# Value projection of the memory tokens regrouped into full-bank accumulators, with a reduced-precision centring matmul and a later attention stage

A Trainium2 kernel in Tile, reviewed for correctness before it was run.

## The reference

~~~python
import math
import jax, jax.numpy as jnp
from jax import lax
import numpy as np
D_MODEL = 2048
BATCH = 1
SEQ = 256
DEPTH = 2
DEC_BATCH = 1
DEC_SEQ = 64
PAST_LEN = 512
CHUNK = 64
N_A_LAYERS = DEPTH // 2
N_B_LAYERS = DEPTH - N_A_LAYERS
HEAD_DIM = 128
D_MIX = D_MODEL
D_MEM = D_MIX // 4
N_MEM_HEADS = D_MEM // HEAD_DIM
D_MAIN = D_MIX - D_MEM
N_SB_HEADS = D_MAIN // HEAD_DIM
CONV_W = 3
N_MEM = 256
D_FF = 4 * D_MODEL
Q_BLOCK = 128
K_BLOCK = 128
ALPHA = (2.0 * DEPTH) ** 0.25
BETA = (8.0 * DEPTH) ** -0.25
LN_EPS = 1e-5
kernel_name = 'yoco_shortconv_stickbreak_step'
def layer_norm(x, g, b):
    xf = x.astype(jnp.float32)
    mu = jnp.mean(xf, axis=-1, keepdims=True)
    var = jnp.mean(jnp.square(xf - mu), axis=-1, keepdims=True)
    y = (xf - mu) * lax.rsqrt(var + LN_EPS) * g.astype(jnp.float32) + b.astype(jnp.float32)
    return y.astype(x.dtype)
def short_conv(u, w, prev):
    T = u.shape[1]
    up = jnp.concatenate([prev, u], axis=1)
    y = up[:, 0:T] * w[:, 0]
    for j in range(1, CONV_W):
        y = y + up[:, j:j + T] * w[:, j]
    return y, up[:, -(CONV_W - 1):]
def mem_attend(q, mk, mv):
    s = jnp.einsum('bthd,bmhd->bhtm', q, mk).astype(jnp.float32) / math.sqrt(HEAD_DIM)
    p = jax.nn.softmax(s, axis=-1).astype(mv.dtype)
    return jnp.einsum('bhtm,bmhd->bthd', p, mv)
def stick_breaking(q, k, v, q_start):
    B, Tq, H, Dh = q.shape
    Tk = k.shape[1]
    qb = Q_BLOCK if Tq % Q_BLOCK == 0 else Tq
    nq = Tq // qb
    nk = -(-Tk // K_BLOCK)
    pad = nk * K_BLOCK - Tk
    k = jnp.pad(k, ((0, 0), (0, pad), (0, 0), (0, 0)))
    v = jnp.pad(v, ((0, 0), (0, pad), (0, 0), (0, 0)))
    kb = k.reshape(B, nk, K_BLOCK, H, Dh).transpose(1, 0, 2, 3, 4)
    vb = v.reshape(B, nk, K_BLOCK, H, Dh).transpose(1, 0, 2, 3, 4)
    k_pos = jnp.arange(nk * K_BLOCK, dtype=jnp.int32).reshape(nk, K_BLOCK)
    qs = q.reshape(B, nq, qb, H, Dh).transpose(1, 0, 2, 3, 4)
    q_pos = (q_start + jnp.arange(Tq, dtype=jnp.int32)).reshape(nq, qb)
    scale = 1.0 / math.sqrt(Dh)
    def q_block(args):
        qi, qp = args
        def k_step(carry, kargs):
            acc, out = carry
            ki, vi, kp = kargs
            z = jnp.einsum('bqhd,bkhd->bhqk', qi, ki).astype(jnp.float32) * scale
            valid = kp[None, :] < qp[:, None]
            u = jnp.where(valid, jax.nn.log_sigmoid(-z), 0.0)
            suffix = lax.cumsum(u, axis=3, reverse=True) - u
            log_a = jax.nn.log_sigmoid(z) + suffix + acc[..., None]
            a = jnp.where(valid, jnp.exp(log_a), 0.0)
            out = out + jnp.einsum('bhqk,bkhd->bhqd', a, vi.astype(jnp.float32))
            return (acc + jnp.sum(u, axis=-1), out), None
        init = (jnp.zeros((B, H, qb), jnp.float32), jnp.zeros((B, H, qb, Dh), jnp.float32))
        (_, out), _ = lax.scan(k_step, init, (kb, vb, k_pos), reverse=True)
        return out.transpose(0, 2, 1, 3)
    o = lax.map(q_block, (qs, q_pos))
    return o.transpose(1, 0, 2, 3, 4).reshape(B, Tq, H, Dh).astype(q.dtype)
def mem_kv_from_tokens(mem, w_mem_kv):
    kv = jnp.einsum('bmd,lde->lbme', mem, w_mem_kv)
    B = mem.shape[0]
    mk = kv[..., :D_MEM].reshape(DEPTH, B, N_MEM, N_MEM_HEADS, HEAD_DIM)
    mv = kv[..., D_MEM:].reshape(DEPTH, B, N_MEM, N_MEM_HEADS, HEAD_DIM)
    return mk, mv
def trunk(x, conv_prev, k_past, v_past, mem_k, mem_v, q_start,
          w_in_a, conv_w, w_in_b, w_kv, w_out, w_ff1, w_ff2, ln_g, ln_b):
    B, T, _ = x.shape
    conv_states = []
    k_new = None
    v_new = None
    k_all = None
    v_all = None
    for layer in range(DEPTH):
        if layer < N_A_LAYERS:
            h = x @ w_in_a[layer]
            xin = h[..., :D_MAIN]
            gate_b = h[..., D_MAIN:2 * D_MAIN]
            gate_c = h[..., 2 * D_MAIN:3 * D_MAIN]
            q_m = h[..., 3 * D_MAIN:]
            cu, st = short_conv(gate_c * xin, conv_w[layer], conv_prev[layer])
            conv_states.append(st)
            main = gate_b * cu
        else:
            if k_new is None:
                kv = x @ w_kv
                k_new = kv[..., :D_MAIN].reshape(B, T, N_SB_HEADS, HEAD_DIM)
                v_new = kv[..., D_MAIN:].reshape(B, T, N_SB_HEADS, HEAD_DIM)
                if k_past is None:
                    k_all, v_all = k_new, v_new
                else:
                    k_all = jnp.concatenate([k_past, k_new], axis=1)
                    v_all = jnp.concatenate([v_past, v_new], axis=1)
            h = x @ w_in_b[layer - N_A_LAYERS]
            q_sb = h[..., :D_MAIN].reshape(B, T, N_SB_HEADS, HEAD_DIM)
            q_m = h[..., D_MAIN:]
            main = stick_breaking(q_sb, k_all, v_all, q_start).reshape(B, T, D_MAIN)
        mo = mem_attend(q_m.reshape(B, T, N_MEM_HEADS, HEAD_DIM), mem_k[layer], mem_v[layer])
        mix = jnp.concatenate([main, mo.reshape(B, T, D_MEM)], axis=-1) @ w_out[layer]
        x = layer_norm(ALPHA * x + mix, ln_g[layer, 0], ln_b[layer, 0])
        f = jnp.square(jax.nn.relu(x @ w_ff1[layer])) @ w_ff2[layer]
        x = layer_norm(ALPHA * x + f, ln_g[layer, 1], ln_b[layer, 1])
    return x, jnp.stack(conv_states), k_new, v_new
def setup_inputs(seed: int = 0) -> dict:
    key = jax.random.key(seed)
    ks = jax.random.split(key, 24)
    def nrm(k, shape, s=1.0):
        return jax.random.normal(k, shape, jnp.float32) * s
    d_in_a = 3 * D_MAIN + D_MEM
    d_in_b = D_MAIN + D_MEM
    return {
        'x_prompt': nrm(ks[0], (BATCH, SEQ, D_MODEL)),
        'x_sample': nrm(ks[1], (DEC_BATCH, DEC_SEQ, D_MODEL)),
        'state_conv': nrm(ks[2], (N_A_LAYERS, DEC_BATCH, CONV_W - 1, D_MAIN)),
        'cache_k': nrm(ks[3], (DEC_BATCH, PAST_LEN, N_SB_HEADS, HEAD_DIM)),
        'cache_v': nrm(ks[4], (DEC_BATCH, PAST_LEN, N_SB_HEADS, HEAD_DIM)),
        'cache_mem_k': nrm(ks[5], (DEPTH, DEC_BATCH, N_MEM, N_MEM_HEADS, HEAD_DIM)),
        'cache_mem_v': nrm(ks[6], (DEPTH, DEC_BATCH, N_MEM, N_MEM_HEADS, HEAD_DIM)),
        'mem_prompt': nrm(ks[7], (BATCH, N_MEM, D_MODEL)),
        'w_in_a': nrm(ks[8], (N_A_LAYERS, D_MODEL, d_in_a), D_MODEL ** -0.5),
        'conv_w': nrm(ks[9], (N_A_LAYERS, D_MAIN, CONV_W), CONV_W ** -0.5),
        'w_in_b': nrm(ks[10], (N_B_LAYERS, D_MODEL, d_in_b), D_MODEL ** -0.5),
        'w_kv': jnp.concatenate([nrm(ks[11], (D_MODEL, D_MAIN), D_MODEL ** -0.5),
                                 nrm(ks[12], (D_MODEL, D_MAIN), D_MODEL ** -0.5 * BETA)], axis=-1),
        'w_mem_kv': jnp.concatenate([nrm(ks[13], (DEPTH, D_MODEL, D_MEM), D_MODEL ** -0.5),
                                     nrm(ks[14], (DEPTH, D_MODEL, D_MEM), D_MODEL ** -0.5 * BETA)], axis=-1),
        'w_out': nrm(ks[15], (DEPTH, D_MIX, D_MODEL), D_MIX ** -0.5 * BETA),
        'w_ff1': nrm(ks[16], (DEPTH, D_MODEL, D_FF), D_MODEL ** -0.5),
        'w_ff2': nrm(ks[17], (DEPTH, D_FF, D_MODEL), D_FF ** -0.5 * BETA),
        'ln_g': 1.0 + nrm(ks[18], (DEPTH, 2, D_MODEL), 0.01),
        'ln_b': nrm(ks[19], (DEPTH, 2, D_MODEL), 0.01),
    }
def reference(x_prompt, x_sample, state_conv, cache_k, cache_v, cache_mem_k, cache_mem_v,
              mem_prompt, w_in_a, conv_w, w_in_b, w_kv, w_mem_kv, w_out, w_ff1, w_ff2,
              ln_g, ln_b):
    mem_k_p, mem_v_p = mem_kv_from_tokens(mem_prompt, w_mem_kv)
    conv_zero = jnp.zeros((N_A_LAYERS, x_prompt.shape[0], CONV_W - 1, D_MAIN), x_prompt.dtype)
    y_prompt, conv_p, k_p, v_p = trunk(
        x_prompt, conv_zero, None, None, mem_k_p, mem_v_p, 0,
        w_in_a, conv_w, w_in_b, w_kv, w_out, w_ff1, w_ff2, ln_g, ln_b)
    y_sample, conv_s, k_s, v_s = trunk(
        x_sample, state_conv, cache_k, cache_v, cache_mem_k, cache_mem_v, cache_k.shape[1],
        w_in_a, conv_w, w_in_b, w_kv, w_out, w_ff1, w_ff2, ln_g, ln_b)
    return (y_prompt, y_sample, conv_p, conv_s, k_p, v_p, k_s, v_s, mem_k_p, mem_v_p)
_drawn_inputs = setup_inputs
def setup_inputs(seed=0):
    import zlib
    import numpy as np
    out = dict(_drawn_inputs(seed))
    spreads = {}
    factors = {'cache_k': 12.981, 'cache_mem_k': 2.789, 'ln_g': 2.814, 'ln_b': 2.742, 'cache_v': 2.877}
    for name, (base, spread) in spreads.items():
        noise = np.random.default_rng([zlib.crc32(name.encode()), seed]).standard_normal(out[name].shape)
        drawn = base * np.exp(spread * noise) if base else spread * noise
        out[name] = __import__('jax').numpy.asarray(drawn.astype(out[name].dtype))
    for name, factor in factors.items():
        out[name] = (out[name] * factor).astype(out[name].dtype)
    return out
~~~

## The kernel before

This version passed the check below.

~~~python
from contextlib import ExitStack
import math
import numpy as np
import concourse.bass as bass
import concourse.tile as tile
from concourse import mybir
from concourse._compat import with_exitstack
F32 = mybir.dt.float32
F32R = mybir.dt.float32r
BF16 = mybir.dt.bfloat16
AF = mybir.ActivationFunctionType
ALU = mybir.AluOpType
AX = mybir.AxisListType
P = 128
DM = 2048
KT = DM // P
TP, TS = 256, 64
T = TP + TS
DFF = 8192
NM = 256
NMH = 4
DMEM = NMH * P
NH = 12
PAST = 512
CW = 256
CK = 4
NKC = KT // CK
AHEAD = 4
CUTS = (0, 1, 2, CK)
EARLY = 8
ALPHA = math.sqrt(2.0)
EPS = 1e-5
QSCALE = 1.0 / math.sqrt(P)
BIG = -1e30
@with_exitstack
def encoder_step(
    ctx: ExitStack,
    tc: tile.TileContext,
    xT: bass.AP,
    memT: bass.AP,
    w_in_a: bass.AP,
    w_in_b: bass.AP,
    w_mem: bass.AP,
    w_out: bass.AP,
    w_ff1: bass.AP,
    w_ff2: bass.AP,
    ck: bass.AP,
    cv: bass.AP,
    cmk: bass.AP,
    cmv: bass.AP,
    conv_w: bass.AP,
    state: bass.AP,
    ln_g: bass.AP,
    ln_b: bass.AP,
    y_out: bass.AP,
    conv_out: bass.AP,
    k_out: bass.AP,
    v_out: bass.AP,
    mk_out: bass.AP,
    mv_out: bass.AP,
):
    nc = tc.nc
    const = ctx.enter_context(tc.tile_pool(name="const", bufs=1))
    big = ctx.enter_context(tc.tile_pool(name="big", bufs=1))
    wpool = ctx.enter_context(tc.tile_pool(name="w", bufs=4))
    mkv = ctx.enter_context(tc.tile_pool(name="mkv", bufs=1))
    pacc = ctx.enter_context(tc.tile_pool(name="pacc", bufs=4, space=bass.MemoryType.PSUM))
    paux = ctx.enter_context(tc.tile_pool(name="paux", bufs=1, space=bass.MemoryType.PSUM))
    mm = nc.tensor.matmul
    work = None
    nc.scalar.preload_act_table_set("natural_log_exp_and_others")
    with tc.tile_pool(name="early", bufs=1) as early:
        filled = early.tile([P, 512], BF16, name="filled")
        nc.vector.memset(filled, 1.0)
        unused = paux.tile([P, 512], F32, name="av")
        for _ in range(EARLY):
            mm(unused, lhsT=filled[:, :P], rhs=filled, start=True, stop=True)
    res = big.tile([P, KT, T], F32, name="res")
    ident = const.tile([P, P], F32, name="ident")
    nc.gpsimd.memset(ident, 0.0)
    nc.gpsimd.affine_select(out=ident, in_=ident, pattern=[[-1, P]], compare_op=ALU.not_equal,
                            fill=1.0, base=0, channel_multiplier=1)
    one = const.tile([P, 1], F32, name="one")
    nc.vector.memset(one, 1.0)
    mask_p = const.tile([P, 3, P], F32, name="mask_p")
    nc.gpsimd.memset(mask_p, 0.0)
    nc.gpsimd.affine_select(out=mask_p[:, 0:3:2, :], in_=mask_p[:, 0:3:2, :], pattern=[[0, 2], [-1, P]],
                            compare_op=ALU.is_gt, fill=BIG, base=0, channel_multiplier=1)
    mask_s = const.tile([P, 2, TS], F32, name="mask_s")
    nc.gpsimd.memset(mask_s, 0.0)
    for i in range(2):
        nc.gpsimd.affine_select(out=mask_s[:, i, :], in_=mask_s[:, i, :], pattern=[[-1, TS]], compare_op=ALU.is_gt,
                                fill=BIG, base=-i * TS, channel_multiplier=1)
    nc.gpsimd.affine_select(out=mask_s[:, 1, :], in_=mask_s[:, 1, :], pattern=[[0, TS]], compare_op=ALU.is_ge,
                            fill=0.0, base=-TS, channel_multiplier=1)
    nc.vector.tensor_tensor(out=mask_s[:, 0, :], in0=mask_s[:, 0, :], in1=mask_s[:, 1, :], op=ALU.add)
    onesm = const.tile([P, P], F32, name="onesm")
    nc.vector.memset(onesm, 1.0 / DM)
    onesr = const.tile([P, P], F32R, name="onesr")
    nc.vector.tensor_copy(onesr, onesm)
    cw = const.tile([P, NH, 3], F32, name="cw")
    nc.gpsimd.dma_start(out=cw, in_=conv_w)
    st = const.tile([P, NH, 2], F32, name="st")
    nc.gpsimd.dma_start(out=st, in_=state)
    lgb = const.tile([P, 2, 4, KT], F32, name="lgb")
    nc.gpsimd.dma_start(out=lgb[:, 0], in_=ln_g)
    nc.gpsimd.dma_start(out=lgb[:, 1], in_=ln_b)
    lg, lb = lgb[:, 0], lgb[:, 1]
    cst = const.tile([P, NH, 2, 2], F32, name="cst")
    xh = big.tile([P, KT, T + 2], F32R, name="xh")
    xl = big.tile([P, KT, T + 2], F32R, name="xl")
    mneg = const.tile([P, T], F32, name="mneg")
    rstd = const.tile([P, T], F32, name="rstd")
    def split(hi, lo, src):
        nc.scalar.copy(hi, src)
        nc.vector.tensor_tensor(out=lo, in0=src, in1=hi.bitcast(F32), op=ALU.subtract)
    def load_split(jobs, cuts=(0, CK), raws=None):
        raws = raws or [wpool.tile([P, CK, CW], F32, name="raw", bufs=3) for _ in jobs]
        for a, b in zip(cuts[:-1], cuts[1:]):
            for raw, (src, hi, lo) in zip(raws, jobs):
                nc.sync.dma_start(out=raw[:, a:b, :], in_=src[:, a:b, :])
            for raw, (src, hi, lo) in zip(raws, jobs):
                split(hi[:, a:b, :], lo[:, a:b, :], raw[:, a:b, :])
    def pair():
        return (wpool.tile([P, CK, CW], F32R, name="hi", bufs=5), wpool.tile([P, CK, CW], F32R, name="lo", bufs=5))
    def chunk(src):
        hi, lo = pair()
        load_split([(src, hi, lo)])
        return hi, lo
    stages = []
    now = [0, 0]
    def later(gap, fn, lag=2):
        stages.append((now[0] + lag, gap, fn))
    def tick():
        now[0] += 1
        if stages and now[0] >= max(stages[0][0], now[1] + stages[0][1]):
            now[1] = now[0]
            stages.pop(0)[2]()
    def gemm(panels, ah, al, on_tile, width=T, after=None):
        accs = [[pacc.tile([P, 512], F32, name="acc") for _ in range(CW // P)] for _ in panels]
        n = len(panels[0])
        for c in range(n):
            for i, panel in enumerate(panels):
                hi, lo = chunk(panel[c])
                for j in range(CW // P):
                    acc = accs[i][j][:, :width]
                    cols = slice(j * P, (j + 1) * P)
                    for k in range(CK):
                        kt = c * CK + k
                        mm(acc, lhsT=lo[:, k, cols], rhs=ah[:, kt, :width], start=kt == 0, stop=False)
                        mm(acc, lhsT=hi[:, k, cols], rhs=al[:, kt, :width], start=False, stop=False)
                        mm(acc, lhsT=hi[:, k, cols], rhs=ah[:, kt, :width], start=False, stop=kt == n * CK - 1)
                    if c == n - 1:
                        on_tile(i, j, acc)
                    tick()
            if after:
                after(c)
    def mem_kv(layer, whats, between=None, first=None):
        accs = {}
        for what in whats:
            for i in range(4):
                accs[what, i] = (pacc.tile([P, 512], F32, name="acc") if what == 0 else
                                 paux.tile([P, 512], F32, name=("zs", "zp", "tp", "av")[i]))[:, :NM]
        parts = [(what, part) for what in whats for part in range(2)]
        def products(c, what, part, wh, wl, ks):
            for j in range(2):
                acc = accs[what, 2 * part + j]
                cols = slice(j * P, (j + 1) * P)
                for k in ks:
                    kt = c * CK + k
                    mh, ml = memh[:, kt, :], meml[:, kt, :]
                    start, stop = kt == 0, kt == KT - 1
                    if what == 0:
                        mm(acc, lhsT=wh[:, k, cols], rhs=mh, start=start, stop=False)
                        mm(acc, lhsT=wh[:, k, cols], rhs=ml, start=False, stop=False)
                        mm(acc, lhsT=wl[:, k, cols], rhs=mh, start=False, stop=stop)
                    else:
                        mm(acc, lhsT=mh[:, cols], rhs=wh[:, k, :], start=start, stop=False)
                        mm(acc, lhsT=ml[:, cols], rhs=wh[:, k, :], start=False, stop=False)
                        mm(acc, lhsT=mh[:, cols], rhs=wl[:, k, :], start=False, stop=stop)
                if c == NKC - 1 and CK - 1 in ks:
                    if what == 0:
                        h = part * 2 + j
                        nc.scalar.copy(mk_sb[:, h, :], acc)
                        nc.gpsimd.dma_start(out=mk_out[layer, h], in_=mk_sb[:, h, :])
                    else:
                        half = slice(part * CW, (part + 1) * CW)
                        nc.scalar.copy(mv_sb[:, j, half], acc)
                        nc.gpsimd.dma_start(out=mv_out[layer, j, :, half], in_=mv_sb[:, j, half])
        for c in range(NKC):
            s = slice(c * CK, (c + 1) * CK)
            mem = (memT[c], memh[:, s, :], meml[:, s, :])
            if first and c == 0:
                ws = [pair() for _ in parts]
                jobs = [mem] + [(w_mem[layer, 2 * what + part, c], *w) for (what, part), w in zip(parts, ws)]
                raws = [first.tile([P, CK, CW], F32, name=f"raw{i}") for i in range(len(jobs) - 1)]
                raws.append(wpool.tile([P, CK, CW], F32, name="raw", bufs=3))
                for cut in zip(CUTS[:-1], CUTS[1:]):
                    load_split(jobs, cut, raws)
                    for (what, part), w in zip(parts, ws):
                        products(c, what, part, *w, range(*cut))
            else:
                for i, (what, part) in enumerate(parts):
                    w = pair()
                    job = (w_mem[layer, 2 * what + part, c], *w)
                    load_split([mem, job] if first and i == 0 else [job])
                    products(c, what, part, *w, range(CK))
            if between:
                between(c)
    phases = []
    def wk():
        if phases:
            phases.pop().close()
        phases.append(ExitStack())
        ctx.callback(phases[-1].close)
        return phases[-1].enter_context(tc.tile_pool(name="work", bufs=2))
    def mem_tiles(pool):
        mk_sb = pool.tile([P, NMH, NM], F32, name="mk_sb")
        mv_sb = pool.tile([P, 2, DMEM], F32, name="mv_sb")
        smk = pool.tile([P, NMH, NM], F32, name="smk")
        smv = pool.tile([P, 2, DMEM], F32, name="smv")
        return mk_sb, mv_sb, smk, smv
    def mem_attend(h, qm, mixh, mixl, lag=2):
        if h % 2 == 0:
            held["qm"] = qm
            return
        heads = ((h - 1, held.pop("qm")), (h, qm))
        banks = ("zs", "zp")
        d = {"p": []}
        def softmax(s, tag):
            n = s.shape[1]
            nmx = work.tile([P, 2], F32, name="nmx")[:, :n]
            nc.vector.tensor_reduce(out=nmx, in_=s, axis=AX.X, op=ALU.max, negate=True)
            p = work.tile([P, n, NM], F32, name="p", tag=tag)
            sm = work.tile([P, 2], F32, name="sm")
            for i in range(n):
                nc.scalar.activation(p[:, i, :], s[:, i, :], AF.Exp, bias=nmx[:, i:i + 1], scale=1.0,
                                     accum_out=sm[:, i:i + 1])
            nc.vector.reciprocal(sm[:, :n], sm[:, :n])
            for i in range(n):
                nc.vector.tensor_scalar(out=p[:, i, :], in0=p[:, i, :], scalar1=sm[:, i:i + 1], scalar2=None,
                                        op0=ALU.mult)
            return p
        def scores():
            ss = []
            for (hh, q), bank in zip(heads, banks):
                s = paux.tile([P, 2, NM], F32, name=bank)
                for i in range(2):
                    mm(s[:, i, :], lhsT=q[:, i * P:(i + 1) * P], rhs=mk_sb[:, hh, :], start=i == 0, stop=True,
                       skip_group_check=True)
                ss.append(s)
            s = paux.tile([P, 4, P], F32, name="tp")[:, 0:2, :].rearrange("p a b -> p (a b)")
            for i, (hh, q) in enumerate(heads):
                mm(s[i * TS:(i + 1) * TS, :], lhsT=q[:, TP:T], rhs=smk[:, hh, :], start=True, stop=True,
                   skip_group_check=True)
            d["p"] = [softmax(s_, "cvS") for s_ in ss]
            d["ps"] = softmax(s.unsqueeze(1), "a")
        def turn():
            d["pT"] = []
            for p, bank in zip(d["p"], banks):
                t = paux.tile([P, 2, TP], F32, name=bank)
                for i in range(2):
                    for b in range(2):
                        nc.tensor.transpose(t[:, b, i * P:(i + 1) * P], p[:, i, b * P:(b + 1) * P], ident)
                pT = work.tile([P, 2, TP], F32, name="pT", tag="cvS")
                nc.vector.tensor_copy(pT, t)
                d["pT"].append(pT)
            t = paux.tile([P, 4, P], F32, name="tp")[:, 0:2, :]
            for b in range(2):
                nc.tensor.transpose(t[:, b, :], d["ps"][:, 0, b * P:(b + 1) * P], ident)
            d["pTs"] = work.tile([P, 2, P], F32, name="pTs", tag="vT")
            nc.vector.tensor_copy(d["pTs"], t)
        def values():
            os_ = [paux.tile([P, 512], F32, name=bank) for bank in ("av", "zs")]
            for (hh, _), o, pT in zip(heads, os_, d["pT"]):
                for b in range(2):
                    mm(o[:, :TP], lhsT=mv_sb[:, b, hh * P:(hh + 1) * P], rhs=pT[:, b, :], start=b == 0, stop=b == 1,
                       skip_group_check=True)
            for i, ((hh, _), o) in enumerate(zip(heads, os_)):
                for b in range(2):
                    for f in range(2):
                        mm(o[f * 64:(f + 1) * 64, TP:T], lhsT=smv[:, b, hh * P + f * 64:hh * P + (f + 1) * 64],
                           rhs=d["pTs"][:, b, i * TS:(i + 1) * TS], start=False, stop=b == 1, skip_group_check=True)
                split(mixh[:, NH + hh, :], mixl[:, NH + hh, :], o[:, :T])
        later(1, scores, lag)
        later(3, turn)
        later(2, values)
    class Norm:
        def __init__(self, idx, factor, last=False):
            self.idx, self.factor, self.last, self.turn = idx, factor, last, 0
            if last:
                self.ng = const.tile([P, KT], F32, name="ng")
                nc.scalar.mul(self.ng, lg[:, idx, :], -1.0)
            else:
                nc.scalar.copy(xh[:, :, T], lgb[:, 0, idx, :])
                nc.scalar.copy(xh[:, :, T + 1], lgb[:, 1, idx, :])
                nc.vector.tensor_tensor(out=xl[:, :, T], in0=lgb[:, 0, idx, :], in1=xh[:, :, T].bitcast(F32),
                                        op=ALU.subtract)
                nc.vector.tensor_tensor(out=xl[:, :, T + 1], in0=lgb[:, 1, idx, :], in1=xh[:, :, T + 1].bitcast(F32),
                                        op=ALU.subtract)
        def ahead(self, m):
            r, g, hi = res[:, m, :], lg[:, self.idx, m:m + 1], xh[:, m, :T]
            if self.last:
                if m < KT - 1:
                    nc.scalar.mul(r, r, g)
                return
            nc.scalar.mul(hi, r, g)
            nc.vector.scalar_tensor_tensor(out=xl[:, m, :T], in0=r, scalar=g, in1=hi.bitcast(F32),
                                           op0=ALU.mult, op1=ALU.subtract)
        def add(self, m, acc):
            f = self.factor
            if m < 4:
                nc.vector.scalar_tensor_tensor(out=res[:, m, :], in0=res[:, m, :], scalar=f, in1=acc,
                                               op0=ALU.mult, op1=ALU.add)
                if m == 3:
                    self.center()
                return
            nc.vector.tensor_tensor(out=res[:, m, :], in0=acc, in1=res[:, m, :], op=ALU.add)
            last = m == KT - 1
            sq = work.tile([P, T], F32, name="sq")
            nc.scalar.activation(sq, res[:, m, :], AF.Square)
            if not (last and self.last):
                nc.vector.tensor_tensor(out=self.s1, in0=self.s1, in1=res[:, m, :], op=ALU.add)
                nc.vector.tensor_tensor(out=self.s2, in0=self.s2, in1=sq, op=ALU.add)
            self.ahead(m)
            if last:
                self.finish(sq)
        def center(self):
            f = self.factor
            self.s1 = work.tile([P, T], F32, name="s1", bufs=1)
            self.s2 = work.tile([P, T], F32, name="s2", bufs=1)
            nc.vector.tensor_tensor(out=self.s1, in0=res[:, 0, :], in1=res[:, 1, :], op=ALU.add)
            nc.vector.tensor_tensor(out=self.s1, in0=self.s1, in1=res[:, 2, :], op=ALU.add)
            nc.vector.tensor_tensor(out=self.s1, in0=self.s1, in1=res[:, 3, :], op=ALU.add)
            cp = paux.tile([P, 512], F32, name="zp")[:, :T]
            mm(cp, lhsT=onesm, rhs=self.s1, start=True, stop=True)
            c = work.tile([P, T], F32, name="cen", bufs=1)
            nc.scalar.mul(c, cp, DM / (4 * P))
            for m in range(KT):
                if m < 4:
                    nc.vector.tensor_tensor(out=res[:, m, :], in0=res[:, m, :], in1=c, op=ALU.subtract)
                else:
                    nc.vector.scalar_tensor_tensor(out=res[:, m, :], in0=res[:, m, :], scalar=f, in1=c,
                                                   op0=ALU.mult, op1=ALU.subtract)
            for m in range(4):
                sq = work.tile([P, T], F32, name="sq")
                nc.scalar.activation(self.s2 if m == 0 else sq, res[:, m, :], AF.Square)
                if m == 0:
                    nc.vector.tensor_copy(self.s1, res[:, 0, :])
                else:
                    nc.vector.tensor_tensor(out=self.s1, in0=self.s1, in1=res[:, m, :], op=ALU.add)
                    nc.vector.tensor_tensor(out=self.s2, in0=self.s2, in1=sq, op=ALU.add)
                self.ahead(m)
        def mean(self, out, s, tag):
            hi = work.tile([P, T], F32R, name="sh", tag="sq")
            lo = work.tile([P, T], F32R, name="sl", tag=tag, bufs=1)
            split(hi, lo, s)
            mm(out, lhsT=onesr, rhs=hi, start=True, stop=False)
            mm(out, lhsT=onesr, rhs=lo, start=False, stop=True)
        def finish(self, sq):
            m1 = paux.tile([P, 512], F32, name="zp")[:, :T]
            m2 = paux.tile([P, 512], F32, name="zs")[:, :T]
            if self.last:
                mm(m1, lhsT=onesm, rhs=self.s1, start=True, stop=False)
                mm(m2, lhsT=onesm, rhs=self.s2, start=True, stop=False)
                mm(m1, lhsT=onesm, rhs=res[:, KT - 1, :], start=False, stop=True)
                mm(m2, lhsT=onesm, rhs=sq, start=False, stop=True)
            else:
                self.mean(m1, self.s1, "cen")
                self.mean(m2, self.s2, "r0")
            msq = work.tile([P, T], F32, name="msq", bufs=1)
            nc.scalar.activation(msq, m1, AF.Square)
            if not self.last:
                nc.scalar.mul(mneg, m1, -1.0)
            var = work.tile([P, T], F32, name="var", bufs=1)
            nc.vector.scalar_tensor_tensor(out=var, in0=m2, scalar=EPS, in1=msq, op0=ALU.add, op1=ALU.subtract)
            r0 = work.tile([P, T], F32, name="r0", bufs=1)
            nc.scalar.activation(r0, var, AF.Ln)
            nc.scalar.activation(r0, r0, AF.Exp, scale=-0.5)
            nc.vector.scalar_tensor_tensor(out=msq, in0=r0, scalar=-0.5, in1=r0, op0=ALU.mult, op1=ALU.mult)
            nc.vector.tensor_tensor(out=var, in0=msq, in1=var, op=ALU.mult)
            nc.vector.scalar_tensor_tensor(out=rstd, in0=var, scalar=1.5, in1=r0, op0=ALU.add, op1=ALU.mult)
            if self.last:
                self.write(m1)
        def write(self, m1):
            rstd_p = paux.tile([P, 512], F32, name="av")[:, :T]
            nc.scalar.copy(rstd_p, rstd)
            for m in range(KT):
                r, g, b = res[:, m, :], lg[:, self.idx, m:m + 1], lb[:, self.idx, m:m + 1]
                if m < KT - 1:
                    nc.vector.scalar_tensor_tensor(out=r, in0=m1, scalar=self.ng[:, m:m + 1], in1=r,
                                                   op0=ALU.mult, op1=ALU.add)
                else:
                    nc.vector.tensor_tensor(out=r, in0=r, in1=m1, op=ALU.subtract)
                if m % 8 in (3, 5, 7):
                    nc.vector.tensor_tensor(out=r, in0=r, in1=rstd_p, op=ALU.mult)
                else:
                    nc.gpsimd.tensor_tensor(out=r, in0=r, in1=rstd, op=ALU.mult)
                if m < KT - 1:
                    nc.scalar.activation(r, r, AF.Identity, bias=b)
                else:
                    nc.scalar.activation(r, r, AF.Identity, bias=b, scale=g)
                nc.sync.dma_start(out=y_out[:, m, :], in_=r)
        def normalise(self, turn):
            self.turn += 1
            def some(first):
                c = self.turn - first
                return slice(c * CK, (c + 1) * CK) if 0 <= c < NKC else None
            s = some(2)
            if s:
                r = res[:, s, :]
                nc.vector.tensor_tensor(out=r, in0=r, in1=mneg.unsqueeze(1).to_broadcast([P, CK, T]), op=ALU.add)
                nc.vector.tensor_tensor(out=r, in0=r, in1=rstd.unsqueeze(1).to_broadcast([P, CK, T]), op=ALU.mult)
                for m in range(s.start, s.stop):
                    nc.scalar.activation(res[:, m, :], res[:, m, :], AF.Identity, bias=lb[:, self.idx, m:m + 1],
                                         scale=lg[:, self.idx, m:m + 1])
            s = some(turn)
            if s:
                split(xh[:, s, :T], xl[:, s, :T], res[:, s, :])
        def finished(self, acc, tag="qT"):
            wgb = work.tile([P, 2], F32, name="wgb")
            nc.scalar.copy(wgb, acc[:, T:T + 2])
            n, bufs = {"npr": (3 * P, 1), "nsm": (9 * TS, 1)}.get(tag, (T, 2))
            t = work.tile([P, n], F32, name="fin", tag=tag, bufs=bufs)[:, :T]
            nc.vector.scalar_tensor_tensor(out=t, in0=mneg, scalar=wgb[:, 0:1], in1=acc[:, :T], op0=ALU.mult, op1=ALU.add)
            nc.vector.tensor_tensor(out=t, in0=t, in1=rstd, op=ALU.mult)
            return t, wgb[:, 1:2]
    def out_proj(layer, mixh, mixl):
        norm = Norm(2 * layer, ALPHA)
        for p in range(8):
            gemm([[w_out[layer, p, c] for c in range(NKC)]], mixh, mixl,
                 lambda i, j, acc, p=p: norm.add(2 * p + j, acc))
        return norm
    def feed_forward(layer, before):
        for g in range(4):
            hh = big.tile([P, KT, T], F32R, name="mh")
            hl = big.tile([P, KT, T], F32R, name="ml")
            def hidden(m, acc):
                r = work.tile([P, T], F32, name="rl")
                if g == 0 and m < 2 * AHEAD:
                    t, wb = before.finished(acc)
                    nc.scalar.activation(r, t, AF.Relu, bias=wb)
                else:
                    nc.scalar.activation(r, acc, AF.Relu)
                s = work.tile([P, T], F32, name="rs")
                nc.vector.tensor_tensor(out=s, in0=r, in1=r, op=ALU.mult)
                split(hh[:, m, :], hl[:, m, :], s)
            def added(m, acc):
                if g == 3:
                    norm.add(m, acc)
                else:
                    nc.vector.scalar_tensor_tensor(out=res[:, m, :], in0=res[:, m, :], scalar=ALPHA if g == 0 else 1.0,
                                                   in1=acc, op0=ALU.mult, op1=ALU.add)
            for p in range(0, 8, 2):
                first = g == 0 and p < AHEAD
                gemm([[w_ff1[layer, 8 * g + p + i, c] for c in range(NKC)] for i in range(2)], xh, xl,
                     lambda i, j, acc, p=p: hidden(2 * (p + i) + j, acc),
                     width=T + 2 if first else T, after=(lambda _: before.normalise(NKC + 2)) if g == 0 else None)
            if g == 3:
                norm = Norm(2 * layer + 1, 1.0, last=layer == 1)
            for p in range(8):
                gemm([[w_ff2[layer, p, 4 * g + c] for c in range(NKC)]], hh, hl,
                     lambda i, j, acc, p=p: added(2 * p + j, acc))
        return norm
    first_mem = ExitStack()
    mems = [mem_tiles(first_mem.enter_context(tc.tile_pool(name="mkv0", bufs=1))), mem_tiles(mkv)]
    memh = big.tile([P, KT, T], F32R, name="memh", tag="mh")[:, :, :NM]
    meml = big.tile([P, KT, T], F32R, name="meml", tag="ml")[:, :, :NM]
    def load_x(c):
        s = slice(c * CK, (c + 1) * CK)
        tc.keep_in_program_order(nc.sync.dma_start(out=res[:, s, :], in_=xT[:, s, :]))
        split(xh[:, s, :T], xl[:, s, :T], res[:, s, :])
    def load_mem(layer):
        for dst, src in zip(mems[layer][2:], (cmk, cmv)):
            tc.keep_in_program_order(nc.sync.dma_start(out=dst, in_=src[layer]))
    mk_sb, mv_sb, smk, smv = mems[0]
    with tc.tile_pool(name="first", bufs=1) as first:
        mem_kv(0, (0, 1), first=first)
    mk_sb, mv_sb, smk, smv = mems[1]
    mem_kv(1, (0,), lambda c: load_x(c // 2) if c % 2 else None)
    mem_kv(1, (1,), lambda c: load_x(2 + c // 2) if c % 2 == 0 else None)
    mk_sb, mv_sb, smk, smv = mems[0]
    load_mem(0)
    mixh = big.tile([P, KT, T], F32R, name="mh")
    mixl = big.tile([P, KT, T], F32R, name="ml")
    held = {}
    def in_a(m, acc):
        if m < NMH:
            qm = work.tile([P, T], F32, name="qm", tag="qT")
            nc.scalar.mul(qm, acc, QSCALE)
            mem_attend(m, qm, mixh, mixl)
            return
        f, what = divmod(m - NMH, 3)
        if what == 0:
            xin = work.tile([P, T], F32, name="xin", bufs=1)
            nc.scalar.copy(xin, acc)
            held["xin"] = xin
        elif what == 1:
            u = work.tile([P, T + 4], F32, name="u", bufs=1)
            nc.vector.memset(u[:, 0:2], 0.0)
            nc.vector.tensor_copy(u[:, TP + 2:TP + 4], st[:, f, :])
            xin = held["xin"]
            nc.vector.tensor_tensor(out=u[:, 2:TP + 2], in0=acc[:, :TP], in1=xin[:, :TP], op=ALU.mult)
            nc.vector.tensor_tensor(out=u[:, TP + 4:], in0=acc[:, TP:], in1=xin[:, TP:], op=ALU.mult)
            nc.vector.tensor_copy(cst[:, f, 0, :], u[:, TP:TP + 2])
            nc.vector.tensor_copy(cst[:, f, 1, :], u[:, T + 2:T + 4])
            y = work.tile([P, T + 2], F32, name="y")
            nc.vector.tensor_scalar(out=y, in0=u[:, 0:T + 2], scalar1=cw[:, f, 0:1], scalar2=None, op0=ALU.mult)
            for j in (1, 2):
                nc.vector.scalar_tensor_tensor(out=y, in0=u[:, j:j + T + 2], scalar=cw[:, f, j:j + 1], in1=y,
                                               op0=ALU.mult, op1=ALU.add)
            held["y"] = y
        else:
            y = held["y"]
            nc.vector.tensor_tensor(out=y[:, :TP], in0=acc[:, :TP], in1=y[:, :TP], op=ALU.mult)
            nc.vector.tensor_tensor(out=y[:, TP + 2:], in0=acc[:, TP:], in1=y[:, TP + 2:], op=ALU.mult)
            split(mixh[:, f, :TP], mixl[:, f, :TP], y[:, :TP])
            split(mixh[:, f, TP:], mixl[:, f, TP:], y[:, TP + 2:])
    work = wk()
    for p in range(20):
        gemm([[w_in_a[p, c] for c in range(NKC)]], xh, xl, lambda i, j, acc, p=p: in_a(2 * p + j, acc))
        if p == 4:
            load_mem(1)
    nc.gpsimd.dma_start(out=conv_out, in_=cst)
    assert not stages
    phases.pop().close()
    first_mem.close()
    mk_sb, mv_sb, smk, smv = mems[1]
    work = wk()
    norm = out_proj(0, mixh, mixl)
    norm = feed_forward(0, norm)
    mixh = big.tile([P, KT, T], F32R, name="mh")
    mixl = big.tile([P, KT, T], F32R, name="ml")
    kw = dict(skip_group_check=True)
    def before_tokens(n):
        w = n.shape[1]
        nc.vector.tensor_tensor_scan(out=n[:, ::-1], data0=one.to_broadcast([P, w]), data1=n[:, ::-1], initial=0.0,
                                     op0=ALU.mult, op1=ALU.add)
    def stick_z(h, d):
        kT, qT = d["kT"], d["qT"]
        d["ckT"] = ckT = work.tile([P, PAST], F32, name="ckT")
        nc.gpsimd.dma_start(out=ckT, in_=ck[h])
        heads = (held.get("even"), d)
        held["even"] = d
        def z():
            if "values" in held:
                held.pop("values")()
            zp = paux.tile([P, 512], F32, name="zp")
            mm(zp[:, 0:P], lhsT=qT[:, 0:P], rhs=kT[:, 0:P], start=True, stop=True, **kw)
            mm(zp[:, P:3 * P], lhsT=qT[:, P:TP], rhs=kT[:, 0:TP], start=False, stop=True, **kw)
            if "sample" in held:
                held.pop("sample")()
            if h % 2:
                zs = paux.tile([P, PAST], F32, name="zs")
                for i, e in enumerate(heads):
                    half = slice(i * TS, (i + 1) * TS)
                    mm(zs[half, :], lhsT=e["qT"][:, TP:T], rhs=e["ckT"], start=True, stop=True, **kw)
                for i, e in enumerate(heads):
                    half = slice(i * TS, (i + 1) * TS)
                    mm(zp[half, 3 * P:3 * P + TS], lhsT=e["qT"][:, TP:T], rhs=e["kT"][:, TP:T], start=False, stop=True,
                       **kw)
            d["ap"] = ap = work.tile([P, 3 * P], F32, name="npr", bufs=1)
            n = work.tile([P, 3 * P], F32, name="a")
            nc.vector.tensor_tensor(out=ap, in0=zp[:, :3 * P], in1=mask_p.rearrange("p a b -> p (a b)"), op=ALU.add)
            nc.scalar.activation(n, ap, AF.Abs)
            nc.scalar.activation(n, n, AF.Exp, scale=-1.0)
            nc.scalar.activation(n, n, AF.Ln, bias=1.0)
            nc.vector.scalar_tensor_tensor(out=n, in0=ap, scalar=0.0, in1=n, op0=ALU.max, op1=ALU.add)
            before_tokens(n[:, 0:P])
            before_tokens(n[:, P:3 * P])
            nc.vector.tensor_tensor(out=ap, in0=ap, in1=n, op=ALU.subtract)
            nc.scalar.activation(ap, ap, AF.Exp)
            if h % 2:
                d["as"] = as_ = work.tile([P, PAST + TS], F32, name="nsm", bufs=1)
                ns = work.tile([P, PAST + TS], F32, name="ns", bufs=1)
                own = as_[:, PAST:]
                nc.vector.tensor_tensor(out=own, in0=zp[:, 3 * P:3 * P + TS], in1=mask_s[:, 0, :], op=ALU.add)
                nc.scalar.activation(ns[:, :PAST], zs, AF.Abs)
                nc.scalar.activation(ns[:, PAST:], own, AF.Abs)
                nc.scalar.activation(ns, ns, AF.Exp, scale=-1.0)
                nc.scalar.activation(ns, ns, AF.Ln, bias=1.0)
                for zz, nn in ((zs, ns[:, :PAST]), (own, ns[:, PAST:])):
                    nc.vector.scalar_tensor_tensor(out=nn, in0=zz, scalar=0.0, in1=nn, op0=ALU.max, op1=ALU.add)
                before_tokens(ns)
                nc.vector.tensor_tensor(out=as_[:, :PAST], in0=zs, in1=ns[:, :PAST], op=ALU.subtract)
                nc.vector.tensor_tensor(out=own, in0=own, in1=ns[:, PAST:], op=ALU.subtract)
                nc.scalar.activation(as_, as_, AF.Exp)
        later(1, z)
    def stick_a(h, d):
        vT = d["vT"]
        d["cvS"] = cvS = work.tile([P, 4, P], F32, name="cvS")
        nc.gpsimd.dma_start(out=cvS, in_=cv[h])
        even = held["pair"] if h % 2 else None
        held["pair"] = d
        def turn():
            if "back" in held:
                held.pop("back")()
            vt = paux.tile([P, 4, P], F32, name="tp")
            nc.tensor.transpose(vt[:, 0, :], vT[:, 0:P], ident)
            nc.tensor.transpose(vt[:, 1, :], vT[:, P:TP], ident)
            nc.tensor.transpose(vt[:TS, 2, :], vT[:, TP:T], ident)
            at = paux.tile([P, 4, P], F32, name="zp")
            for b in range(3):
                nc.tensor.transpose(at[:, b, :], d["ap"][:, b * P:(b + 1) * P], ident)
            if h % 2:
                st = paux.tile([P, 4, P], F32, name="zs")
                for b in range(4):
                    nc.tensor.transpose(st[:, b, :], d["as"][:, b * P:(b + 1) * P], ident)
                nc.tensor.transpose(at[:TS, 3, :], d["as"][:, PAST:], ident)
            d["vS"] = vS = work.tile([P, 3, P], F32, name="vS")
            nc.vector.tensor_copy(vS[:, 0:2, :], vt[:, 0:2, :])
            nc.vector.tensor_copy(vS[:TS, 2, :], vt[:TS, 2, :])
            d["aT"] = work.tile([P, 3, P], F32, name="aT", bufs=1)
            nc.vector.tensor_copy(d["aT"], at[:, 0:3, :])
            if h % 2:
                d["asT"] = work.tile([P, 5, P], F32, name="asT", bufs=1)
                nc.scalar.copy(d["asT"][:, 0:4, :], st)
                nc.scalar.copy(d["asT"][:TS, 4, :], at[:TS, 3, :])
            held["values"] = values
        def values():
            vS, aT = d["vS"], d["aT"].rearrange("p a b -> p (a b)")
            o = paux.tile([P, 512], F32, name="av")
            mm(o[:, 0:TP], lhsT=vS[:, 0, :], rhs=aT[:, 0:TP], start=True, stop=False, **kw)
            mm(o[:, P:TP], lhsT=vS[:, 1, :], rhs=aT[:, TP:], start=False, stop=True, **kw)
            split(mixh[:, h, :TP], mixl[:, h, :TP], o[:, :TP])
            if h % 2:
                held["sample"] = sample
        def sample():
            o = paux.tile([P, 4, P], F32, name="tp")[:, 0, :]
            for b in range(5):
                for i, e in ((0, even), (1, d)):
                    half = slice(i * TS, (i + 1) * TS)
                    keys = P if b < 4 else TS
                    mm(o[half, :], lhsT=d["asT"][:keys, b, half], rhs=e["cvS"][:, b, :] if b < 4 else e["vS"][:TS, 2, :],
                       start=b == 0, stop=b == 4, **kw)
            d["os"] = work.tile([P, P], F32, name="os", bufs=1)
            nc.scalar.copy(d["os"], o)
            held["back"] = back
        def back():
            o = paux.tile([P, 4, P], F32, name="zs")[:, 0, :]
            nc.tensor.transpose(o, d["os"], ident)
            o = o.rearrange("p (a b) -> p a b", a=2)
            split(mixh[:, h - 1:h + 1, TP:], mixl[:, h - 1:h + 1, TP:], o)
        later(1, turn, 6)
        if h == NH - 1:
            later(2, lambda: (held.pop("values")(), held.pop("sample")()))
            later(2, lambda: held.pop("back")())
    def in_b(m, acc):
        if m < NMH:
            qm, wb = norm.finished(acc, ("qT", "qT", "npr", "nsm")[m])
            nc.vector.tensor_scalar(out=qm, in0=qm, scalar1=wb, scalar2=QSCALE, op0=ALU.add, op1=ALU.mult)
            mem_attend(m, qm, mixh, mixl, 4)
            return
        h, what = divmod(m - NMH, 3)
        name = ("kT", "qT", "vT")[what]
        if m < 2 * AHEAD:
            t, wb = norm.finished(acc, name)
            nc.scalar.activation(t, t, AF.Identity, bias=wb)
            if what == 1:
                nc.scalar.mul(t, t, QSCALE)
        else:
            t = work.tile([P, T], F32, name=name)
            if what == 1:
                nc.scalar.mul(t, acc, QSCALE)
            else:
                nc.scalar.copy(t, acc)
        held[name] = t
        if what == 1:
            held["d"] = dict(held)
            stick_z(h, held["d"])
        else:
            nc.gpsimd.dma_start(out=(k_out if what == 0 else v_out)[h], in_=t)
        if what == 2:
            held["d"]["vT"] = t
            stick_a(h, held["d"])
    work = wk()
    after = lambda _: norm.normalise(2 * NKC + 2)
    gemm([[w_in_b[p, c] for c in range(NKC)] for p in range(2)], xh, xl, lambda i, j, acc: in_b(2 * i + j, acc),
         width=T + 2, after=after)
    for p in range(2, 20):
        gemm([[w_in_b[p, c] for c in range(NKC)]], xh, xl, lambda i, j, acc, p=p: in_b(2 * p + j, acc),
             width=T + 2 if p < AHEAD else T, after=after if p <= AHEAD else None)
    while stages:
        tick()
    work = wk()
    norm = out_proj(1, mixh, mixl)
    feed_forward(1, norm)
def _panels(w):
    k, n = w.shape
    return np.ascontiguousarray(w.reshape(k // (CK * P), CK, P, n // CW, CW).transpose(3, 0, 2, 1, 4))
def kernel(**inputs):
    import concourse.bacc as _bacc
    import concourse.tile as _tile
    from concourse.bass_utils import run_bass_kernel_spmd as _run
    a = {k: np.asarray(v) for k, v in inputs.items()}
    main = NH * P
    def interleave(parts, tail):
        cat = np.stack([p.reshape(DM, NH, P) for p in parts], axis=2).reshape(DM, 3 * main)
        return np.concatenate([tail, cat], axis=1)
    x = np.concatenate([a["x_prompt"][0], a["x_sample"][0]], axis=0)
    wa, wb, wkv = a["w_in_a"][0], a["w_in_b"][0], a["w_kv"]
    arrays = {
        "xT": x.T.reshape(KT, P, T).transpose(1, 0, 2),
        "memT": a["mem_prompt"][0].T.reshape(NKC, CK, P, NM).transpose(0, 2, 1, 3),
        "w_in_a": _panels(interleave([wa[:, :main], wa[:, 2 * main:3 * main], wa[:, main:2 * main]], wa[:, 3 * main:])),
        "w_in_b": _panels(interleave([wkv[:, :main], wb[:, :main], wkv[:, main:]], wb[:, main:])),
        "w_mem": np.stack([_panels(w) for w in a["w_mem_kv"]]),
        "w_out": np.stack([_panels(w) for w in a["w_out"]]),
        "w_ff1": np.stack([_panels(w) for w in a["w_ff1"]]),
        "w_ff2": np.stack([_panels(w) for w in a["w_ff2"]]),
        "ck": a["cache_k"][0].transpose(1, 2, 0),
        "cv": a["cache_v"][0].reshape(4, P, NH, P).transpose(2, 1, 0, 3),
        "cmk": a["cache_mem_k"][:, 0].transpose(0, 3, 2, 1),
        "cmv": a["cache_mem_v"][:, 0].reshape(2, 2, P, DMEM).transpose(0, 2, 1, 3),
        "conv_w": a["conv_w"][0].reshape(NH, P, 3).transpose(1, 0, 2),
        "state": a["state_conv"][0, 0].T.reshape(NH, P, 2).transpose(1, 0, 2),
        "ln_g": a["ln_g"].reshape(4, KT, P).transpose(2, 0, 1),
        "ln_b": a["ln_b"].reshape(4, KT, P).transpose(2, 0, 1),
    }
    outs = {
        "y_out": (P, KT, T), "conv_out": (P, NH, 2, 2), "k_out": (NH, P, T), "v_out": (NH, P, T),
        "mk_out": (2, NMH, P, NM), "mv_out": (2, 2, P, DMEM),
    }
    nc = _bacc.Bacc("TRN2", target_bir_lowering=False, num_devices=1)
    arrays = {k: np.ascontiguousarray(v) for k, v in arrays.items()}
    args = [nc.dram_tensor(k, v.shape, mybir.dt.from_np(v.dtype), kind="ExternalInput").ap() for k, v in arrays.items()]
    args += [nc.dram_tensor(k, s, F32, kind="ExternalOutput").ap() for k, s in outs.items()]
    with _tile.TileContext(nc) as tc:
        encoder_step(tc, *args)
    r = _run(nc, [arrays], core_ids=[0]).results[0]
    y = r["y_out"].transpose(1, 0, 2).reshape(DM, T).T
    conv = r["conv_out"].transpose(2, 3, 1, 0).reshape(2, 2, main)
    k = r["k_out"].transpose(2, 0, 1)
    v = r["v_out"].transpose(2, 0, 1)
    c = np.ascontiguousarray
    return (
        c(y[:TP][None]), c(y[TP:][None]),
        c(conv[0][None, None]), c(conv[1][None, None]),
        c(k[:TP][None]), c(v[:TP][None]), c(k[TP:][None]), c(v[TP:][None]),
        c(r["mk_out"].transpose(0, 3, 1, 2)[:, None]),
        c(r["mv_out"].reshape(2, NM, NMH, P)[:, None]),
    )
~~~

## The change

The value half of the memory projection now streams both 256-column weight panels through one matmul of 512 output columns. Each stationary block of memory tokens then serves twice the columns, and two full PSUM banks replace four half-filled ones. Weight tiles for values hold two k-rows of both panels, and the first layer keeps its staging tiles in the `first` pool for all chunks. The provisional centre in `Norm.center` uses the `F32R` ones matrix, and the stick-breaking `turn` stage is queued one tick later to give its inputs more time.

~~~diff
--- before.py
+++ after.py
@@ -155,57 +155,72 @@
                     tick()
             if after:
                 after(c)
     def mem_kv(layer, whats, between=None, first=None):
-        accs = {}
-        for what in whats:
-            for i in range(4):
-                accs[what, i] = (pacc.tile([P, 512], F32, name="acc") if what == 0 else
-                                 paux.tile([P, 512], F32, name=("zs", "zp", "tp", "av")[i]))[:, :NM]
-        parts = [(what, part) for what in whats for part in range(2)]
-        def products(c, what, part, wh, wl, ks):
+        keys = [pacc.tile([P, 512], F32, name="acc")[:, :NM] for _ in range(4)] if 0 in whats else []
+        values = [paux.tile([P, 512], F32, name=name) for name in ("zs", "zp")] if 1 in whats else []
+        def key_products(c, part, wh, wl, ks):
             for j in range(2):
-                acc = accs[what, 2 * part + j]
-                cols = slice(j * P, (j + 1) * P)
+                acc, cols = keys[2 * part + j], slice(j * P, (j + 1) * P)
                 for k in ks:
                     kt = c * CK + k
                     mh, ml = memh[:, kt, :], meml[:, kt, :]
-                    start, stop = kt == 0, kt == KT - 1
-                    if what == 0:
-                        mm(acc, lhsT=wh[:, k, cols], rhs=mh, start=start, stop=False)
-                        mm(acc, lhsT=wh[:, k, cols], rhs=ml, start=False, stop=False)
-                        mm(acc, lhsT=wl[:, k, cols], rhs=mh, start=False, stop=stop)
-                    else:
-                        mm(acc, lhsT=mh[:, cols], rhs=wh[:, k, :], start=start, stop=False)
-                        mm(acc, lhsT=ml[:, cols], rhs=wh[:, k, :], start=False, stop=False)
-                        mm(acc, lhsT=mh[:, cols], rhs=wl[:, k, :], start=False, stop=stop)
+                    mm(acc, lhsT=wh[:, k, cols], rhs=mh, start=kt == 0, stop=False)
+                    mm(acc, lhsT=wh[:, k, cols], rhs=ml, start=False, stop=False)
+                    mm(acc, lhsT=wl[:, k, cols], rhs=mh, start=False, stop=kt == KT - 1)
                 if c == NKC - 1 and CK - 1 in ks:
-                    if what == 0:
-                        h = part * 2 + j
-                        nc.scalar.copy(mk_sb[:, h, :], acc)
-                        nc.gpsimd.dma_start(out=mk_out[layer, h], in_=mk_sb[:, h, :])
-                    else:
-                        half = slice(part * CW, (part + 1) * CW)
-                        nc.scalar.copy(mv_sb[:, j, half], acc)
-                        nc.gpsimd.dma_start(out=mv_out[layer, j, :, half], in_=mv_sb[:, j, half])
+                    h = part * 2 + j
+                    nc.scalar.copy(mk_sb[:, h, :], acc)
+                    nc.gpsimd.dma_start(out=mk_out[layer, h], in_=mk_sb[:, h, :])
+        def halves(t):
+            return t.rearrange("p (a k) n -> p a k n", a=2)
+        def load_values(c, half, raw, hi, lo, a, b):
+            for part in range(2):
+                nc.sync.dma_start(out=halves(raw)[:, part, a:b, :],
+                                  in_=w_mem[layer, 2 + part, c][:, 2 * half + a:2 * half + b, :])
+            split(halves(hi)[:, :, a:b, :], halves(lo)[:, :, a:b, :], halves(raw)[:, :, a:b, :])
+        def value_products(c, half, wh, wl, ks):
+            for j in range(2):
+                acc, cols = values[j].rearrange("p (a n) -> p a n", a=2), slice(j * P, (j + 1) * P)
+                for k in ks:
+                    kt = c * CK + 2 * half + k
+                    mh, ml = memh[:, kt, cols], meml[:, kt, cols]
+                    mm(acc, lhsT=mh, rhs=halves(wh)[:, :, k, :], start=kt == 0, stop=False)
+                    mm(acc, lhsT=ml, rhs=halves(wh)[:, :, k, :], start=False, stop=False)
+                    mm(acc, lhsT=mh, rhs=halves(wl)[:, :, k, :], start=False, stop=kt == KT - 1)
+                if c == NKC - 1 and half == 1:
+                    nc.scalar.copy(mv_sb[:, j, :], values[j])
+                    nc.gpsimd.dma_start(out=mv_out[layer, j], in_=mv_sb[:, j, :])
         for c in range(NKC):
             s = slice(c * CK, (c + 1) * CK)
             mem = (memT[c], memh[:, s, :], meml[:, s, :])
+            if first:
+                raws = [first.tile([P, CK, CW], F32, name=f"raw{i}") for i in range(4)]
+                raws.append(wpool.tile([P, CK, CW], F32, name="raw", bufs=3))
             if first and c == 0:
-                ws = [pair() for _ in parts]
-                jobs = [mem] + [(w_mem[layer, 2 * what + part, c], *w) for (what, part), w in zip(parts, ws)]
-                raws = [first.tile([P, CK, CW], F32, name=f"raw{i}") for i in range(len(jobs) - 1)]
-                raws.append(wpool.tile([P, CK, CW], F32, name="raw", bufs=3))
-                for cut in zip(CUTS[:-1], CUTS[1:]):
-                    load_split(jobs, cut, raws)
-                    for (what, part), w in zip(parts, ws):
-                        products(c, what, part, *w, range(*cut))
+                ws = [pair() for _ in range(4)]
+                jobs = [mem] + [(w_mem[layer, part, c], *ws[part]) for part in range(2)]
+                for a, b in zip(CUTS[:-1], CUTS[1:]):
+                    half = a // 2
+                    load_split(jobs, (a, b), raws)
+                    load_values(c, half, raws[3 + half], *ws[2 + half], a - 2 * half, b - 2 * half)
+                    for part in range(2):
+                        key_products(c, part, *ws[part], range(a, b))
+                    value_products(c, half, *ws[2 + half], range(a - 2 * half, b - 2 * half))
             else:
-                for i, (what, part) in enumerate(parts):
+                for part in range(2) if keys else ():
                     w = pair()
-                    job = (w_mem[layer, 2 * what + part, c], *w)
-                    load_split([mem, job] if first and i == 0 else [job])
-                    products(c, what, part, *w, range(CK))
+                    job = (w_mem[layer, part, c], *w)
+                    if first:
+                        load_split([mem, job] if part == 0 else [job], raws=raws[:2] if part == 0 else raws[2:3])
+                    else:
+                        load_split([job])
+                    key_products(c, part, *w, range(CK))
+                for half in range(2) if values else ():
+                    w = pair()
+                    raw = raws[3 + half] if first else wpool.tile([P, CK, CW], F32, name="raw", bufs=3)
+                    load_values(c, half, raw, *w, 0, 2)
+                    value_products(c, half, *w, range(2))
             if between:
                 between(c)
     phases = []
     def wk():
@@ -330,11 +345,12 @@
             self.s1 = work.tile([P, T], F32, name="s1", bufs=1)
             self.s2 = work.tile([P, T], F32, name="s2", bufs=1)
             nc.vector.tensor_tensor(out=self.s1, in0=res[:, 0, :], in1=res[:, 1, :], op=ALU.add)
             nc.vector.tensor_tensor(out=self.s1, in0=self.s1, in1=res[:, 2, :], op=ALU.add)
-            nc.vector.tensor_tensor(out=self.s1, in0=self.s1, in1=res[:, 3, :], op=ALU.add)
+            sh = work.tile([P, T], F32R, name="sh", tag="sq")
+            nc.vector.tensor_tensor(out=sh, in0=self.s1, in1=res[:, 3, :], op=ALU.add)
             cp = paux.tile([P, 512], F32, name="zp")[:, :T]
-            mm(cp, lhsT=onesm, rhs=self.s1, start=True, stop=True)
+            mm(cp, lhsT=onesr, rhs=sh, start=True, stop=True)
             c = work.tile([P, T], F32, name="cen", bufs=1)
             nc.scalar.mul(c, cp, DM / (4 * P))
             for m in range(KT):
                 if m < 4:
@@ -640,9 +656,9 @@
             o = paux.tile([P, 4, P], F32, name="zs")[:, 0, :]
             nc.tensor.transpose(o, d["os"], ident)
             o = o.rearrange("p (a b) -> p a b", a=2)
             split(mixh[:, h - 1:h + 1, TP:], mixl[:, h - 1:h + 1, TP:], o)
-        later(1, turn, 6)
+        later(1, turn, 7)
         if h == NH - 1:
             later(2, lambda: (held.pop("values")(), held.pop("sample")()))
             later(2, lambda: held.pop("back")())
     def in_b(m, acc):
~~~

## The check

The check is the build for the chip, then a run in the instruction-level simulator with its race detector on. The run must end, and the outputs must be finite and agree with the reference within bounds. The ways it can end:

A. it passes
B. a data race: two accesses to the same memory (SBUF, PSUM or DRAM) that nothing orders, a PSUM bank conflict among them
C. a semaphore race: a wait that different increments can meet, or an increment or clear that is not ordered with a wait and can change what the wait sees
D. deadlock or hang: instructions wait on each other for ever, whether the build finds the cycle, the simulator stops, or the run times out
E. NaN or inf turns up in an output or on the way
F. wrong values: finite, but they differ from the reference by more than the check allows
G. a read of memory that was never written or still holds another tile's data, or an access out of bounds
H. the build refuses the kernel: no space, an operand or instruction that the hardware rules do not allow, or a check of the builder such as low-precision accumulation
I. the chip stops the program with an error

## The review, before the run

**Value tile indexing.** `halves` views `[P, 4, 256]` as (panel, k in half, column). `load_values` fills `halves(raw)[:, part, a:b, :]` from rows `2 * half + a:2 * half + b` of panel `2 + part`. The cuts (0,1), (1,2), (2,4) give half 0 with local 0:1 and 1:2, then half 1 with 0:2. Every k-row is loaded and split before `value_products` reads it. In the other branch, `load_values(c, half, raw, *w, 0, 2)` fills the whole tile. No unwritten read is found.

**Accumulation.** `kt = c * CK + 2 * half + k` runs from 0 to 15 once per token block. `start` is set only on the first product at kt 0 and `stop` only on the last at kt 15. Each `values[j]` owns a full bank (512 fp32), so one `start` cannot clear another group's bits. Key groups remain in four separate `pacc` banks. Evacuation needs `c == NKC - 1 and half == 1`, which follows kt 15.

**Shapes.** The moving operand is `halves(wh)[:, :, k, :]`, `[P, 2, 256]`, and the output view is also `[P, 2, 256]`. The total of 512 columns meets the moving and bank limits that the Trainium skill's "TensorE: Matmul & The Clock Gate" page gives. The split operands have three free dims, one of size 1 in the short cuts, or are contiguous. Columns land as panel × 256 + n, which matches `mv_sb[:, j, :]` and `mv_out[layer, j]`.

**Staging slots.** Tags `raw0` to `raw3` have one slot each and are now taken on every chunk. All readers of chunk c precede the first write of chunk c+1, and those splits wait on nothing from c+1. The fifth staging tile uses the three-slot `raw` tag. Chunk 0 holds four hi/lo pairs out of five slots, first written in order `ws[0]` to `ws[3]`. Chunk 1 takes the fifth, then waits for `ws[0]`, whose readers are already queued. No cycle results, and the SBUF footprint does not grow.

**Interleaved regions.** The second cut writes elements 256–511 and 768–1023 of a value tile while matmuls may still read 0–255 and 512–767. These are disjoint bytes. A tracker working on bounding ranges would only add a wait. This is the least familiar access pattern in the change and the place that deserves the least trust.

**Other PSUM tags.** `zs` and `zp` pass from layer 0 values to layer 1 values after the scalar copies. `tp` and `av` are merely left idle during this phase. Eight banks are still the total.

**Centring.** `sh` is an `F32R` tile written by a vector op, as the existing `lo` tiles are, and `onesr` holds 1/2048, exact at reduced precision. It shares tag `sq` with two slots, and its only reader is the next matmul. Rounding changes `c` slightly, but the same per-token `c` is subtracted from all 16 blocks. LayerNorm is invariant to that shift, and `finish` still computes the remaining mean from a split or in full fp32. `self.s1` is rewritten from `res[:, 0, :]` only after the partial sum has been read.

**Stage lag 7.** Count ticks from the start of `in_b`. Key, query and value outputs arrive at 22, 23, 30 for head 0 and 31, 38, 39 for head 1, with a period of 24 per two heads. `z0` runs at 29, `turn0` at 37 (was 36), `z1` at 40, `turn1` at 46 (was 45), `z2` at 49, `turn2` at 61. The queue is FIFO, so stage order is unchanged. The tick to 46 still precedes the `on_tile` for head 2's key, so no projection output moves across a `turn`.

Single-slot `npr`, `nsm`, `aT`, `asT` and `os` keep their write-read-rewrite order. `cvS` of head 0 is last read by `sample` inside `z2` at 49, before head 2's load at 54. The final `while stages: tick()` drains everything before the pool closes.

**Python scope.** `raws` is referenced outside the first layer only under `if first`. The conditional `for … in range(2) if keys else ()` is valid. Argument orders match.

A 91%, B 2%, C 0.5%, D 2%, E 0.5%, F 1%, G 1%, H 1.5%, I 0.5%.
Forecast: A.

## The result

The version passed the check. It also gave the right result on a Trainium2 chip.

## Which parts matter

Each of these was run through the same check:

- the change without its part at lines 334 to 336 (from `nc.vector.tensor_tensor(out=self.s1, in0=self.s1, in1=res[:, 3, :], op`) of the kernel before: passed the check

## Why

**One accumulation group per value bank.** The old code gave each panel and token block its own bank. The new code puts both panels of token block `j` into `values[j]`, one full bank of 512 fp32.

It is safe because one matmul writes both panels at once: `rhs=halves(wh)[:, :, k, :]` is `[P, 2, 256]`, the same shape as `acc`. So `start=kt == 0` fires once per bank, on its first product. With `kt = c * CK + 2 * half + k`, four chunks of two halves of two rows give 0 to 15 once each.

Two slips would give wrong sums on the chip, both not run. One is `start=k == 0`, which restarts the sum in every half. The other is a separate start for each panel in the shared bank: the Trainium skill's page "PSUM — Partial Sum Buffer" says a starting matmul clears the status bits of the whole bank. The first panel's next product would then overwrite its partial sum.

**Rows loaded before rows used.** In the first chunk of layer 0 the cuts are (0,1), (1,2), (2,4), and `half = a // 2` gives halves 0, 0, 1. `load_values` and `value_products` both take `a - 2 * half` and `b - 2 * half`, so each fills and reads local rows 0, 1, then 0 to 1. Passing `a, b` unshifted on the last cut would index past a two-row half (not run).

The second cut writes row 1 of both panels while matmuls may still read row 0. The byte ranges do not meet, and the race detector accepted the whole program.

**Staging and pair slots.** `raw0` to `raw3` have one slot each and are taken again on every chunk of layer 0. The splits that read them stand earlier in code than the next chunk's loads and need nothing from that chunk.

Chunk 0 holds four of five `hi`/`lo` slots, first written in allocation order, since `ws[2]` belongs to half 0 and `ws[3]` to half 1. Chunk 1's first key pair takes the fifth slot. Its second waits for a slot of chunk 0, whose matmuls all stand earlier in code, so no cycle forms.

**Evacuation.** The copy into `mv_sb[:, j, :]` runs under `c == NKC - 1 and half == 1`, after `kt` 15. Panel `2 + part` lands at columns `part * 256`, which is the order of `mv_out[layer, j]`.

**The centre.** `sh` holds the sum of four blocks as `F32R`, and `onesr` is 1/2048, a power of two. Any rounding changes `c` only. The same tile `c` is subtracted from all sixteen blocks, and `finish` measures the remaining mean and variance afterwards, so a common shift per token cancels up to rounding.

The run with the old centring lines also passed. Either form of the centre passes, and the rest of the change passes without this part.

**The later stage.** Counting ticks from the start of the `in_b` phase, lag 7 moves `turn` from 36 to 37 for head 0 and from 45 to 46 for head 1. No `on_tile` falls between the old and new place. The `stages` list is served first in, first out, so `z` of head 1 (tick 40) still follows head 0's `turn`, which reads the single `npr` slot. `sample` runs inside `z` of head 2 at 49, before that head's `cvS` load at 54.

**Not settled.** One run took out the centring alone. The value regrouping, the staging reuse and the lag were each not run alone, and no run shows a gain in time or how much larger a lag would still pass.

## On a chip

This version also gave the right result on a Trainium2 chip, so for it the question is closed as far as that run's inputs and timing go; the number of runs is not shown. The Trainium skill's page "ScalarE: Activation LUTs" reports measured errors of up to 165 ULP for exp.

## The review in hindsight

The forecast was right. The deciding step was "`start` is set only on the first product at kt 0 and `stop` only on the last at kt 15", worked out together with the cut arithmetic for `half`: it covers the one place where two former groups now share a bank.

The centring argument, "the same per-token `c` is subtracted from all 16 blocks", was sound, and the run without that part agrees that nothing hangs on it.

The tick counts (29, 37, 40, 46, 49, 61) recompute correctly from `gemm`, `later` and `tick`. They were carried past head 2 only by the stated period of 24, which the panel order supports. The interleaved half-tile writes were called least trusted; their byte ranges are disjoint, and the check found no race. One detail is loose: the last matmul on `ws[2]` stands earlier in code than the last on `ws[0]`, so the slot that chunk 1 waits for need not be that of `ws[0]`. The conclusion that no cycle forms stands.

## What to carry to other kernels

When two half-bank accumulators that are open at once on the same quadrants are merged into one full bank, check that every matmul writes both halves and the first alone starts, or that one start reaches the bank ahead of all its other products, because a start clears the whole bank's status bits in the quadrants it writes. Then walk the row index through every cut and chunk, and confirm that it visits each contraction step once and that loader and consumer use the same local range. When a provisional statistic loses precision, look for whether one shared value is subtracted everywhere and the exact statistic is taken afterwards; here both forms of the centre passed.
